# A change to a kernel

A Trainium2 kernel in raw Bass. Each change is traced through the code before it is run; then its result is given, and at the end why.

## The inputs

From the reference program:

~~~python
D_MODEL = 2048
BATCH = 1
SEQ = 256
DEPTH = 1
CHUNK = 64
MIX_WIDTH = D_MODEL
POOL_WIDTH = MIX_WIDTH // 2
POOL_WINDOWS = (2, 4, 8, 16)
POOL_GROUP = POOL_WIDTH // len(POOL_WINDOWS)
HGRN_WIDTH = MIX_WIDTH - POOL_WIDTH
HGRN_HEAD_DIM = 128
HGRN_HEADS = HGRN_WIDTH // HGRN_HEAD_DIM
IN_WIDTH = POOL_WIDTH + 4 * HGRN_WIDTH
D_FF = 4 * D_MODEL
EPS = 1e-6
GRID_W = 64
CTX_LEN = 256
N_MIXERS = 3
N_MOD = 6
NEG_INF = -1e30
D_FF_2 = 5632
FFN_CONV = 3
CHUNK_2 = 128
A_WIDTH = 2 * D_MODEL
A_GROUPS = 16
NA_HEADS = 16
NA_HEAD_DIM = D_MODEL // NA_HEADS
NA_KH_MAX = 8
NA_KW = 16
RNN_WIDTH = D_MODEL
RNN_HEADS = 16
RNN_HEAD_DIM = RNN_WIDTH // RNN_HEADS
RNN_CONV = 4
RG_C = 8.0
N_A_LAYERS = (DEPTH + N_MIXERS - 1) // N_MIXERS
N_B_LAYERS = (DEPTH + N_MIXERS - 2) // N_MIXERS
N_C_LAYERS = (DEPTH + N_MIXERS - 3) // N_MIXERS
_drawn_inputs = setup_inputs
def setup_inputs(seed=0):
    out = dict(first_inputs(seed))
    for name, value in second_inputs(seed + 1).items():
        if name != "x":
            out[name + "_2"] = value
    return out
def setup_inputs(seed=0):
    import zlib
    import numpy as np
    out = dict(_drawn_inputs(seed))
    spreads = {}
    factors = {'pool_b': 4.947,
     'ada_b_2': 2.673,
     'ffn_conv_b_2': 7.666,
     'a_g_v_2': 3.61,
     'a_b_s_2': 2.764}
    for name, (base, spread) in spreads.items():
        noise = np.random.default_rng([zlib.crc32(name.encode()), seed]).standard_normal(out[name].shape)
        drawn = base * np.exp(spread * noise) if base else spread * noise
        out[name] = jnp.asarray(drawn.astype(out[name].dtype))
    for name, factor in factors.items():
        out[name] = (out[name] * factor).astype(out[name].dtype)
    return out
~~~

## The kernel

This version passes the check below. Parts that the changes do not touch are left out, as marked.

~~~python
import concourse.bass as bass
from concourse import mybir
from contextlib import ExitStack
F32 = mybir.dt.float32
F32R = mybir.dt.float32r
I32 = mybir.dt.int32
ACT = mybir.ActivationFunctionType
ALU = mybir.AluOpType
AX = mybir.AxisListType
P = 128
T = 256
D = 2048
KT = D // P
NC = 512
MT = NC // P
UK = 2
UW = UK * NC
RING = 4
# ... lines 19 to 22 left out
HEADS = 8
HD = 128
POOLT = 8
WINDOWS = (2, 4, 8, 16)
PAD = 16
# ... lines 28 to 32 left out
G_MLP = 14
G_AV = G_MLP + 32
G_AU = G_AV + 8
G_FF = G_AU + 16
# ... lines 37 to 44 left out
H_A, H_F = 16, 24
S_X, S_MIX, S_X1, S_MLP, S_X2, S_ATT, S_END = range(7)
SQ_MIX, SQ_MLP = 4, 16
ROW_MIX, ROW_MLP, ROW_END, ROW_GATE, ROW_GATE2 = range(5)
def first_unit(j):
    return j * GU if j <= G_DT else G_DT * GU + (j - G_DT) * DTU
# ... lines 51 to 57 left out
def build(nc, xt, wstream, astream, cT, adab, gains, rows, gvrow, cwp, bsp, wsT, poolw, poolp, lbl, masks, corr,
          eye_in, out):
    ctx = ExitStack()
    with ctx:
        ctx.enter_context(nc.sbuf_tensor("slab", [P, SPAN // 4], F32))
# ... lines 63 to 69 left out
        def place(name, offset, shape, dt=F32):
            return nc.alloc_sbuf_tensor_at(name, shape, dt, offset=offset)
        sem = lambda n: ctx.enter_context(nc.semaphore(n))
        KB = 1024
        raw = place("raw", region(16 * KB), [P, RING, UW])
        whi = place("whi", region(16 * KB), [P, RING, UW], F32R)
        wlo = place("wlo", region(16 * KB), [P, RING, UW], F32R)
        xs = place("xs", region(32 * KB), [P, KT, 2 * T], F32R)
        o_hs = region(32 * KB)
        hs = place("hs", o_hs, [P, KT, 2 * T], F32R)
        x = place("x", region(16 * KB), [P, 2, D])
        o_v = region(32 * KB)
        o_out = region(16 * KB)
        o_ada = region(16 * KB)
# ... lines 84 to 89 stand in the diff
        wide = place("wide", o_vs, [P, 2 * NC])
        vs = place("vs", o_vs, [P, 2, NC])
        acc = place("acc", o_out, [P, 2, D])
        ws = place("ws", o_out, [P, 16, P])
# ... lines 94 to 103 left out
        fg = place("fg", o_v, [P, HEADS, T])
        sgt = place("sgt", o_v, [P, 2, HEADS * HD])
        qq = place("qq", o_v + 8 * KB, [P, HEADS, T])
        mixf = place("mixf", o_v + 8 * KB, [P, HEADS, T])
        vv = place("vv", o_v + 16 * KB, [P, 2, HEADS * HD])
# ... lines 109 to 115 left out
        PW = PAD + T
        uu = place("uu", o_out, [P, POOLT, PW])
# ... lines 118 to 127 left out
        gain = place("gain", region(4 * 64), [P, 4, KT])
        cw = place("cw", region(2 * FF2T * 4 * 4), [P, 2 * FF2T, 4])
        bs = place("bs", region(64), [P, 16])
        ab = place("ab", region(4 * 64), [P, 4, KT])
        mod = place("mod", region(4 * 64), [P, 4, KT])
        sc_c = place("sc_c", region(64), [P, KT])
        geff = place("geff", region(64), [P, KT])
        asum = place("asum", region(64), [P, KT])
        eye = place("eye", region(512), [P, P])
        ones = place("ones", region(512), [P, P])
# ... lines 138 to 142 left out
        ssq = place("ssq", region(7 * 32), [P, 7, 2, 4])
        var = place("var", region(64), [P, 7, 2])
        sd = place("sd", region(64), [P, 7, 2])
        rs = place("rs", region(64), [P, 7, 2])
# ... lines 147 to 153 left out
        cf = place("cf", o_vs + 3 * KB + 512, [P, KT])
        bank = [ctx.enter_context(nc.psum_tensor(f"bank{i}", [P, NC], F32)) for i in range(4)]
        mis = [ctx.enter_context(nc.psum_tensor(f"mis{i}", [P, NC], F32)) for i in range(4)]
# ... lines 157 to 162 stand in the diff
        gv_arrived = sem("gv_arrived")
        row_arrived = [sem(f"row_arrived{i}") for i in range(5)]
        out_sent = sem("out_sent")
        hi_ready = sem("hi_ready")
        lo_ready = sem("lo_ready")
        unit_used = sem("unit_used")
        bank_free = sem("bank_free")
# ... lines 170 to 189 left out
        var_ready = sem("var_ready")
        sd_ready = sem("sd_ready")
        rs_ready = sem("rs_ready")
# ... lines 193 to 198 stand in the diff
        mix_hi = sem("mix_hi")
        mix_lo = sem("mix_lo")
        h_sg = sem("h_sg")
# ... lines 202 to 222 left out
        ms_ready = sem("ms_ready")
# ... lines 224 to 238 left out
        def tiles(ap):
            return ap.rearrange("p (a t) -> p a t", a=2)
        def evac_at(j):
            return G_OUT * GU + 12 if j == G_OUT else first_unit(j) + units_of(j)
        block = ctx.enter_context(nc.Block())
        @block.sync
        def _(sp):
            def unit(n):
                if n >= RING:
                    sp.wait_ge(lo_ready, n - RING + 1)
                sp.dma_start(raw[:, n % RING, :], wstream[n:n + 1, :, :].rearrange("o p w -> p (o w)")
                             ).then_inc(raw_arrived[n % RING], 16)
            def ada(k):
                if k >= 2:
                    sp.wait_ge(ada_used, k - 1)
                sp.dma_start(aring[:, k % 2, :], astream[k:k + 1, :, :].rearrange("o p w -> p (o w)")
                             ).then_inc(ada_arrived[k % 2], 16)
            def row(r, dst):
                sp.dma_start(dst[:, :], rows[r:r + 1, :].to_broadcast([P, D])).then_inc(row_arrived[r], 16)
            def spatial_part(g):
# ... lines 259 to 272 stand in the diff
                unit(n)
                m = n - RING
                j, i = (m // GU, m % GU) if m < G_DT * GU else (G_DT, GU)
                if n == 78:
                    sp.wait_ge(h_sc, 18)
                    sp.wait_ge(p_d, 1)
                    row(ROW_MIX, gmix)
                if n == G_MLP * GU + RING:
                    sp.wait_ge(mix_lo, 8)
# ... lines 282 to 286 left out
                if n == (G_AV + 2) * GU:
                    sp.wait_ge(xs_lo, 24)
# ... lines 289 to 293 left out
                if G_AU <= j < G_FF and (j - G_AU) % 8 < 4 and i == 3 and g < 7:
                    sp.wait_ge(vs_ready, g + 1)
# ... lines 296 to 300 left out
            sp.wait_ge(out_act, 1)
            sp.dma_start(out[:, 0, 0:3 * NC], acc[:, 0, 0:3 * NC]).then_inc(out_sent, 16)
            sp.wait_ge(out_dve, 1)
            sp.dma_start(out[:, :, 3 * NC:], acc[:, :, 3 * NC:]).then_inc(out_sent, 16)
            sp.wait_ge(out_dve, 2)
            sp.dma_start(out[:, 1, 0:3 * NC], acc[:, 1, 0:3 * NC]).then_inc(out_sent, 16)
            sp.wait_ge(out_sent, 48)
        @block.tensor
        def _(pe):
            def feature_unit(kt0, n, first, last, pb):
                pe.wait_ge(lo_ready, n + 1)
                slot = n % RING
                for k in range(UK):
                    for m in range(MT):
# ... lines 315 to 321 left out
                        mm = pe.matmul(o, wlo[:, slot, c], h, start=False, stop=sp_, skip_group_check=True)
                mm.then_inc(unit_used, 1)
            def token_unit(src, kt0, n, first, last, pb):
                pe.wait_ge(lo_ready, n + 1)
                slot = n % RING
                for k in range(UK):
                    c = slice(k * NC, (k + 1) * NC)
                    for b in range(2):
# ... lines 330 to 334 left out
                        mm = pe.matmul(o, h, wlo[:, slot, c], start=False, stop=last and k == UK - 1)
                mm.then_inc(unit_used, 1)
            def group(j, src, token=True, wait=None, between=None):
                n, units = first_unit(j), units_of(j)
                if j >= 2:
                    pe.wait_ge(bank_free, 2 * j - 2)
                for u in range(units):
                    if wait:
                        pe.wait_ge(*wait(u))
                    if token:
                        token_unit(src, UK * u, n + u, u == 0, u == units - 1, 2 * (j % 2))
                    else:
                        feature_unit(UK * u, n + u, u == 0, u == units - 1, 2 * (j % 2))
# ... lines 348 to 360 stand in the diff
                        mm = pe.transpose(o, src, eye[:, :])
                mm.then_inc(xt_done, 1)
            def normed(z):
                def wait(u):
                    return xs_lo, 8 * z + u + 1
# ... lines 366 to 374 left out
            def hidden_to_features(hg, pair):
                pe.wait_ge(tok_ready, hg + 1)
                for m in range(MT):
                    for b in range(2):
                        mm = pe.transpose(mis[pair + m // 2][:, (m % 2) * T + b * P:(m % 2) * T + (b + 1) * P],
                                          t1[:, b, m * P:(m + 1) * P], eye[:, :])
                    if m % 2:
                        mm.then_inc(tr_done, 1)
            def ada_columns(c0):
                for c in range(c0, c0 + 8):
                    mm = pe.transpose(mis[c // MT][:, (c % MT) * P:(c % MT + 1) * P], aacc[:, c * P:(c + 1) * P],
                                      eye[:, :])
                mm.then_inc(ada_sum, 1)
            def ada_row(v):
                pe.wait_ge(ada_used, (v + 1) * ADA_PER_VEC)
                for c in range(4):
                    mm = pe.matmul(mis[c][:, :], ones[:, :], aacc[:, c * NC:(c + 1) * NC], start=True, stop=True)
                mm.then_inc(ada_sum, 2)
            def level(hf, l):
# ... lines 394 to 398 left out
                if LEVELS[l] == 128:
                    for h in range(4):
                        mm = pe.matmul(b[:, h * P:(h + 1) * P], kl[:, i, h * T:h * T + P],
                                       qe[:, i, h * P:(h + 1) * P], start=True, stop=True)
                else:
                    for s in range(8):
                        h, tt = s // 2, s % 2
                        mm = pe.matmul(b[:, s * 64:(s + 1) * 64],
                                       kl[:, i, h * T + tt * P:h * T + (tt + 1) * P],
                                       qe[:, i, s * 64:(s + 1) * 64], start=True, stop=True)
                mm.then_inc(h_sc, 1)
            def diagonal(hf):
# ... lines 411 to 413 left out
                for s in range(8):
                    h, tt = s // 2, s % 2
                    mm = pe.matmul(mis[2 + tt][:, h * P:(h + 1) * P], kk[:, h * T + tt * P:h * T + (tt + 1) * P],
                                   qq[:, 4 * hf + h, tt * P:(tt + 1) * P], start=True, stop=True)
                mm.then_inc(h_sc, 1)
            def weigh():
                pe.wait_ge(h_evac, half_level(1, len(LEVELS)) + 1)
                pe.wait_ge(bank_free, 12)
                for hh in range(HEADS):
# ... lines 423 to 427 left out
                    mm = pe.matmul(mis[2 + hf][:, c], sc[:, hf, 1, h, :], v[1], start=False, stop=True)
                mm.then_inc(h_o, 1)
            def pool():
                pe.wait_ge(p_d, 1)
                pe.wait_ge(h_oc, 1)
                for e in range(POOLT):
                    for k in range(2):
                        mm = pe.matmul(mis[e // 2][:, (e % 2) * T:(e % 2 + 1) * T],
                                       pw[:, 2 * (e // 2) + k, (e % 2) * P:(e % 2 + 1) * P],
                                       uu[:, 2 * (e // 2) + k, PAD:], start=k == 0, stop=k == 1)
                mm.then_inc(p_mm, 1)
            def heads_to_features(hf):
                pe.wait_ge(h_y, hf + 1)
                pe.wait_ge(mix_t, 4)
                for hh in range(4 * hf, 4 * hf + 4):
                    for b in range(2):
                        mm = pe.transpose(mis[hh // 2][:, (hh % 2) * T + b * P:(hh % 2) * T + (b + 1) * P],
# ... lines 445 to 452 stand in the diff
                work[(2 + (l + 5) // 8, (l + 5) % 8)] = (0, l)
                work[(4 + (l + 5) // 8, (l + 5) % 8)] = (1, l)
            for j in range(G_OUT):
# ... lines 456 to 461 stand in the diff
                    if (j, u) == (6, 1):
                        weigh()
                    if (j, u) == (8, 5):
# ... lines 465 to 467 left out
                group(j, xs, token=j in (4, 5, 8, 9), wait=normed(0), between=between)
            for i in range(2 * GU):
                g, u = i // (GU // 2) % 2, i % (GU // 2) + i // GU * (GU // 2)
                if u == 0:
                    pe.wait_ge(bank_free, 2 * (G_OUT + g) - 2)
# ... lines 473 to 480 left out
            for q in range(4):
                for p in range(4):
# ... lines 483 to 492 left out
                    group(j, xs, wait=normed(1), between=between)
# ... lines 494 to 513 left out
            def spatial(g):
# ... lines 515 to 517 left out
                for b in range(2):
                    for s in range(2):
                        mm = pe.matmul(mis[b][:, s * T:(s + 1) * T], ws[:, 2 * g + s, :], vs[:, b, s * T:(s + 1) * T],
# ... lines 521 to 546 left out
            for c in range(3):
                ups = 8 if c < 2 else 6
                for p in range(ups):
                    group(G_FF + 12 * c + p, xs, token=False, wait=normed(3),
# ... lines 551 to 554 left out
        def _(act):
# ... lines 556 to 563 left out
            def square_sum(dst, src, total):
                if squares[0]:
                    act.wait_ge(sq_step, squares[0])
                squares[0] += 1
                act.activation(dst, src, ACT.Square, accum_out=total).then_inc(sq_step, 1)
            def split(n):
                if n >= UNITS:
                    return
                slot = n % RING
                act.wait_ge(raw_arrived[slot], 16 * (n // RING + 1))
                if n >= RING:
                    act.wait_ge(unit_used, n - RING + 1)
                act.activation(whi[:, slot, :], raw[:, slot, :], ACT.Copy).then_inc(hi_ready, 1)
            def body(j, evac, after=None, done=0, last=True):
                units = units_of(j)
                for i in range(units):
                    if i == units - 1 and evac:
                        evac()
                    if i >= done and (last or i < units - 1):
                        split(first_unit(j) + RING + i)
                    if after:
                        after(i)
            def sqrt_table():
                act.activation(cell(), one[:, :], ACT.Sqrt)
            def sums_read(s):
                act.activation(cell(), one[:, :], ACT.Copy).then_inc(ss_ready, 1)
            def root(s):
                act.wait_ge(var_ready, s + 1)
                act.activation(sd[:, s, :], var[:, s, :], ACT.Sqrt, bias=eps[:, :], scale=1.0 / D
                               ).then_inc(sd_ready, 1)
            def feature_tmp(z, i):
                act.wait_ge(xt_done, 8 * z + i + 1)
                if i >= 2:
# ... lines 597 to 617 stand in the diff
                    if first:
                        first(i)
                    if 2 <= i < 2 + RING:
                        split(first_unit(j) + RING + i - 2)
            def hidden_hi(hg, tile, pair):
                for m in range(2):
# ... lines 624 to 633 stand in the diff
                    act.wait_ge(h_ff, 1)
                act.activation(sgf[:, :], fg[:, 4 * hf:4 * hf + 4, :], ACT.Sigmoid).then_inc(h_sg, 1)
            def logs(hf):
# ... lines 637 to 643 left out
            def bounds():
                act.activation(sc_c[:, :], cf[:, :], ACT.Sigmoid).then_inc(silu_e, 1)
# ... lines 646 to 652 left out
            def head_roots(hf):
                act.wait_ge(h_ss, hf + 1)
                h4 = slice(4 * hf, 4 * hf + 4)
                act.activation(hv[:, :, h4], hv[:, :, h4], ACT.Sqrt, bias=eps[:, :], scale=1.0 / HD).then_inc(h_sd, 1)
            def mix_pool():
                for i in range(4):
                    act.wait_ge(mix_t, i + 1)
                    act.activation(hs[:, 2 * i:2 * i + 2, 0:T], mixf[:, 2 * i:2 * i + 2, :], ACT.Copy
                                   ).then_inc(mix_hi, 1)
            def mix_heads(i):
                act.wait_ge(h_tr, i + 1)
                for k in range(2):
                    hh = 2 * i + k
                    ins = act.activation(hs[:, 8 + hh, 0:T], mis[i][:, k * T:(k + 1) * T], ACT.Copy,
                                         scale=pp[:, 2, hh:hh + 1])
# ... lines 668 to 691 stand in the diff
                        if l == 0:
                            prep(hf)
                        if l == 1:
                            logs(hf)
                        if 2 <= l <= len(LEVELS) + 1:
                            exps(hf, l - 2)
                    if (j, i) == (6, 3):
                        act.wait_ge(h_o, 1)
                        for c in range(4):
                            ins = act.activation(oo[:, c // 2, (c % 2) * NC:(c % 2 + 1) * NC], mis[c][:, :], ACT.Copy)
                        ins.then_inc(h_oc, 1)
                    if (j, i) == (8, 7):
                        mix_pool()
                    if (j, i) == (9, 1):
                        head_squares(0)
                    if (j, i) == (9, 2):
                        head_roots(0)
                    if (j, i) == (9, 7):
                        mix_heads(0)
                        mix_heads(1)
# ... lines 712 to 726 stand in the diff
                for b in range(2):
                    square_sum(t0[:, b, :], bank[2 * (j % 2) + b][:, :], ssq[:, S_MIX, b, g:g + 1])
                if g == 3:
                    sums_read(S_MIX)
            for g in range(4):
                def after(i, g=g):
                    i += g * GU
                    if i == 0:
                        head_squares(1)
                    if i == 1:
                        head_roots(1)
                    if i == 5:
                        mix_heads(2)
                        mix_heads(3)
                    if i == 11:
                        mix_squares(0)
# ... lines 743 to 749 stand in the diff
            def relu2(j, hg):
                act.wait_ge(unit_used, evac_at(j))
                if hg:
                    act.wait_ge(tr_done, 2 * hg)
                for b in range(2):
                    act.activation(t0[:, b, :], bank[2 * (j % 2) + b][:, :], ACT.Relu, scale=rs[:, S_X1, b:b + 1]
                                   ).then_inc(bank_free, 1)
                for b in range(2):
                    act.wait_ge(bank_free, 2 * j + b + 1)
                    ins = act.activation(t1[:, b, :], t0[:, b, :], ACT.Square)
# ... lines 760 to 766 left out
            for q in range(4):
                for p in range(4):
                    j, hg = G_MLP + 8 * q + p, 4 * q + p
                    def after(i, j=j, p=p, hg=hg):
                        if j == G_MLP and i in (4, 5):
                            x_squares(S_X1, i - 4)
                            if i == 5:
                                sums_read(S_X1)
                        if j == G_MLP and i == 6:
                            root(S_X1)
                            act.wait_ge(rs_ready, S_X1 + 1)
                        if i == 3 and p:
                            hidden_hi(hg - 1, 4 * (p - 1), 2 * ((hg - 1) % 2))
                    body(j, lambda: relu2(j, hg), after=after, done=RING if j == G_MLP else 0)
                for g in range(4):
                    def after(i, q=q, g=g):
                        if i == 3 and g == 0:
                            hidden_hi(4 * q + 3, 12, 2)
                        if q == 3 and g == 3 and i == 5:
                            sqrt_table()
# ... lines 787 to 797 left out
            def gelu_v(j, g):
                act.wait_ge(unit_used, evac_at(j))
                for b in range(2):
                    dst = vtok[:, b, g * NC:(g + 1) * NC]
# ... lines 802 to 822 left out
            for half in range(2):
                for p in range(4):
                    g = 4 * half + p
                    body(G_AU + 8 * half + p, lambda: gelu_u(G_AU + 8 * half + p, g),
                         after=lambda i: hidden_hi(H_A + g - 1, 4 * (p - 1), 2) if i == 3 and p else None)
                for g in range(4):
                    def after(i, g=g):
                        if i == 3 and g == 0:
                            hidden_hi(H_A + 4 * half + 3, 12, 2)
                        if half and g == 3 and i == 5:
                            sqrt_table()
                    body(G_AU + 8 * half + 4 + g, (lambda g=g: gated_squares(S_ATT, g, 0)) if half else None,
                         after=after, last=not (half and g == 3))
# ... lines 836 to 871 left out
                    def after(i, g=g):
                        if c == 2 and g == 3 and i == 2:
                            sqrt_table()
# ... lines 875 to 905 left out
        def _(dve):
# ... lines 907 to 911 left out
            def split(n):
                if n >= UNITS:
                    return
                slot = n % RING
                dve.wait_ge(hi_ready, n + 1)
                dve.tensor_tensor(wlo[:, slot, :], raw[:, slot, :], whi[:, slot, :].bitcast(F32), ALU.subtract
                                  ).then_inc(lo_ready, 1)
            def ada(k):
# ... lines 920 to 926 left out
                dve.scalar_tensor_tensor(out=a, in0=aring[:, k % 2, :], scalar=sc_c[:, kt:kt + 1], in1=a,
                                         op0=ALU.mult, op1=ALU.add).then_inc(ada_used, 1)
            def body(j, evac, after=None, done=0, last=True):
                units = units_of(j)
                for i in range(units):
                    if i == units - 1 and evac:
                        evac()
                    if i >= done and (last or i < units - 1):
                        split(first_unit(j) + RING + i)
                    if (k := ada_tile(j, i)) is not None:
                        ada(k)
                    if after:
                        after(i)
            def ada_take(v):
# ... lines 941 to 945 left out
                dve.tensor_tensor(mod[:, v, :], asum[:, :], ab[:, v, :], ALU.add).then_inc(ada_read, 1)
# ... lines 947 to 953 left out
            def variance(s, w):
                dve.wait_ge(ss_ready, s + 1)
                dve.tensor_reduce(var[:, s, :], ssq[:, s, :, 0:w], AX.X, ALU.add).then_inc(var_ready, 1)
            def inverse(s):
                dve.wait_ge(sd_ready, s + 1)
                dve.reciprocal(rs[:, s, :], sd[:, s, :]).then_inc(rs_ready, 1)
                dve.wait_ge(rs_ready, s + 1)
            def normalised(z, s, i):
                if i >= 3:
                    dve.wait_ge(xt_done, 8 * z + i - 2)
                for b in range(2):
                    ins = dve.tensor_scalar(xn[:, i % 3, b, :], x[:, b, i * T:(i + 1) * T], rs[:, s, b:b + 1], None,
                                            ALU.mult)
                ins.then_inc(xn_ready, 1)
            def normed_sum(s, c, w):
                for b in range(2):
                    o = x[:, b, c:c + w]
                    ins = dve.scalar_tensor_tensor(out=o, in0=acc[:, b, c:c + w], scalar=rs[:, s, b:b + 1], in1=o,
                                                   op0=ALU.mult, op1=ALU.add)
                return ins
            def features_lo(z, i):
# ... lines 975 to 987 stand in the diff
                        split(first_unit(j) + RING + i - 2)
            def hidden_lo(hg, tile, pair):
                for m in range(2):
                    dve.wait_ge(hid_hi, 2 * hg + m + 1)
                    c = slice(tile + 2 * m, tile + 2 * m + 2)
                    dve.tensor_tensor(hs[:, c, T:2 * T], tiles(mis[pair + m][:, :]), hs[:, c, 0:T].bitcast(F32),
                                      ALU.subtract).then_inc(hid_lo, 1)
            def prep(hf):
# ... lines 996 to 998 left out
                link(dve.tensor_scalar(kk[:, :], sgf[:, :], -1.0, 1.0, ALU.mult, ALU.add))
# ... lines 1000 to 1015 left out
            def operands(hf, l):
# ... lines 1017 to 1023 left out
                dve.tensor_tensor(qe[:, i % 2, :].rearrange("p (n m) -> p n m", m=m), halves(qh, m)[:, :, 1, :], e[:, 1],
                                  ALU.mult).then_inc(h_ops, 1)
# ... lines 1026 to 1082 left out
            def gate_heads(hf):
                c = slice(hf * NC, (hf + 1) * NC)
                dve.wait_ge(bank_free, 2 * (8 + hf) + 2)
                dve.wait_ge(h_oc, 1)
                dve.tensor_tensor(oo[:, :, c], oo[:, :, c], sgt[:, :, c], ALU.mult).then_inc(h_og, 1)
# ... lines 1088 to 1109 left out
            def bounds():
                dve.wait_ge(mix_arrived, 16 * 5)
                link(dve.tensor_tensor(lbm[:, :], lb2[:, 0, :], lb2[:, 1, :], ALU.max))
                link(dve.tensor_tensor(lb2[:, 0, :], lb2[:, 0, :], lbm[:, :], ALU.subtract))
                dve.tensor_tensor(lb2[:, 1, :], lb2[:, 1, :], lbm[:, :], ALU.subtract).then_inc(lb_s, 1)
                dve.wait_ge(silu_e, 1)
                link(dve.tensor_tensor(sc_c[:, :], sc_c[:, :], cf[:, :], ALU.mult))
# ... lines 1117 to 1119 left out
                link(dve.tensor_tensor(lbt[:, :], lb2[:, 0, :], lbm[:, :], ALU.mult))
                link(dve.tensor_scalar(oml[:, :], lbt[:, :], -1.0, 1.0, ALU.mult, ALU.add))
            dve.memset(ones[:, :], 1.0)
            dve.memset(eps[:, :], EPS)
            dve.memset(one[:, :], 1.0).then_inc(cst, 1)
# ... lines 1125 to 1136 stand in the diff
                        l = (j - j0) * 8 + i
                        if l == 0:
                            prep(hf)
                        if l == 1:
                            sums(hf)
                        if 2 <= l <= len(LEVELS) + 1:
# ... lines 1143 to 1148 stand in the diff
                        dve.wait_ge(h_sc, 18)
                        dve.memset(uu[:, :, 0:PAD], 0.0)
                        link(dve.memset(sa[:, :, 0:PAD], 0.0))
                        dve.memset(sb_[:, :, 0:PAD], 0.0).then_inc(ms_ready, 1)
                    if (j, i) in ((8, 0), (8, 1), (8, 2)):
                        pooled(i)
                    if (j, i) == (8, 7):
                        pool_out()
                    if (j, i) == (9, 0):
                        pool_lo()
                        gate_heads(0)
                    if (j, i) == (9, 1):
                        head_sums(0)
                    if (j, i) == (9, 2):
                        norm_heads(0)
# ... lines 1164 to 1170 stand in the diff
                    dve.wait_ge(sq_step, SQ_MIX + 2 * g + b + 1)
                    dve.tensor_tensor(acc[:, b, g * NC:(g + 1) * NC], bank[2 * (j % 2) + b][:, :],
                                      gmix[:, g * NC:(g + 1) * NC], ALU.mult).then_inc(bank_free, 1)
            for g in range(4):
                def after(i, g=g):
                    i += g * GU
                    if i == 0:
                        gate_heads(1)
                        head_sums(1)
                    if i == 1:
                        norm_heads(1)
                    if i == 5:
                        heads_lo(2)
                        heads_lo(3)
                    if i == 11:
                        dve.wait_ge(row_arrived[ROW_MIX], 16)
                        take_mix(0)
                body(G_OUT + g, (lambda g=g: take_mix(g)) if g else None, after=after, last=g < 3)
            variance(S_MIX, 4)
# ... lines 1190 to 1196 stand in the diff
                dve.wait_ge(unit_used, evac_at(j))
                for b in range(2):
                    o = acc[:, b, g * NC:(g + 1) * NC]
                    if q:
                        ins = dve.tensor_tensor(o, bank[2 * (j % 2) + b][:, :], o, ALU.add)
                    else:
                        ins = dve.tensor_copy(o, bank[2 * (j % 2) + b][:, :])
                    ins.then_inc(bank_free, 1)
            def take_mlp(j, g):
                dve.wait_ge(unit_used, evac_at(j))
                for b in range(2):
                    o = acc[:, b, g * NC:(g + 1) * NC]
                    dve.tensor_tensor(o, bank[2 * (j % 2) + b][:, :], o, ALU.add).then_inc(y_ready, 1)
                for b in range(2):
                    o = acc[:, b, g * NC:(g + 1) * NC]
                    dve.wait_ge(sq_step, SQ_MLP + 2 * g + b + 1)
                    dve.tensor_tensor(o, o, gmlp[:, g * NC:(g + 1) * NC], ALU.mult).then_inc(bank_free, 1)
            for q in range(4):
                for p in range(4):
                    j, hg = G_MLP + 8 * q + p, 4 * q + p
                    def after(i, j=j, p=p, hg=hg):
                        if j == G_MLP and i == 5:
                            variance(S_X1, 2)
                        if j == G_MLP and i == 6:
                            inverse(S_X1)
                        if i == 3 and p:
                            hidden_lo(hg - 1, 4 * (p - 1), 2 * ((hg - 1) % 2))
                    body(j, None, after=after, done=RING if j == G_MLP else 0)
                for g in range(4):
                    j = G_MLP + 8 * q + 4 + g
                    def after(i, q=q, g=g):
                        if i == 3 and g == 0:
                            hidden_lo(4 * q + 3, 12, 2)
                        if g == 3 and i == 5:
                            ada_take(q)
                            if q == 3:
                                dve.wait_ge(ada_read, 4)
                                dve.wait_ge(row_arrived[ROW_MLP], 16)
                                dve.scalar_tensor_tensor(out=geff[:, :], in0=mod[:, 1, :], scalar=1.0, in1=gain[:, 2, :],
                                                         op0=ALU.add, op1=ALU.mult)
# ... lines 1237 to 1240 left out
            dve.wait_ge(bank_free, 2 * G_AV)
# ... lines 1242 to 1249 left out
            features(2, lambda i: normalised(2, S_X2, i), G_AV,
                     first=lambda i: split(first_unit(G_AV) + RING - 1) if i == 0 else None)
# ... lines 1252 to 1290 left out
                    def after(i, p=p, g=g):
                        if i == 0:
                            scaled_v(g)
                        if i == 1 and not g:
                            gate_take(4, gate2, ROW_GATE)
                        if i == 3 and p:
                            hidden_lo(H_A + g - 1, 4 * (p - 1), 2)
# ... lines 1298 to 1300 left out
                    def after(i, g=g):
                        if i == 3 and g == 0:
                            hidden_lo(H_A + 4 * half + 3, 12, 2)
                        if half == 0 and g == 3 and i == 7:
                            gate_take(5, gate5, ROW_GATE2)
# ... lines 1306 to 1354 left out
                    def after(i, g=g):
                        if c == 2 and g and i == 1:
                            dve.wait_ge(gx_ready, 8 + 2 * g)
                            for b in range(2):
                                k = slice((g - 1) * NC, g * NC)
                                dve.tensor_tensor(acc[:, b, k], x[:, b, k], gend[:, k], ALU.mult)
# ... lines 1361 to 1405 left out
    adab = get("ada_b_2")[0].reshape(6, D)
    def cols(v):
        return v.reshape(-1, P).T
    gains = np.stack([cols(get("norm_mix_pre")[0]), cols(get("norm_mlp_pre")[0]), cols(get("norm_g_2")[0, 0]),
                      cols(get("norm_g_2")[0, 1])], axis=1)
    rows = np.stack([get("norm_mix_post")[0], get("norm_mlp_post")[0], get("final_g_2"), adab[2], adab[5]])
    cw = np.stack([cols(get("ffn_conv_w_2")[0, i]) for i in range(3)] + [cols(get("ffn_conv_b_2")[0])], axis=2)
# ... lines 1413 to 1445 left out
        args.append(nc.dram_tensor(name, a.shape, mybir.dt.from_np(a.dtype), kind="ExternalInput").ap())
# ... lines 1447 to 1450 left out
~~~

## The check

Each version is built for the chip and then run in the instruction-level simulator with its race detector on. The run must end, and the outputs must be finite and agree with the reference within bounds. A version can fail by a data race, a semaphore race, a deadlock, NaN or inf, wrong values, a read of memory that it has not written, or a refusal by the build. The simulator fills memory that was never written with NaN and refuses most reads of bytes that still belong to an earlier tile.

## Change 1, to the kernel above

~~~diff
--- before.py
+++ after.py
@@ -84,6 +84,8 @@
         o_vs = region(4 * KB)
         o_t = region(10 * KB)
         xn = place("xn", o_t, [P, 3, 2, T])
+        rsw = place("rsw", o_t, [P, 2, P])
+        rsb = place("rsb", o_t + KB, [P, T])
         t0 = place("t0", o_t + 2 * KB, [P, 2, NC])
         t1 = place("t1", o_t + 6 * KB, [P, 2, NC])
         gvb = place("gvb", o_t, [P, NC])
@@ -157,6 +159,7 @@
         raw_arrived = [sem(f"raw_arrived{i}") for i in range(RING)]
         ada_arrived = [sem(f"ada_arrived{i}") for i in range(2)]
         x_arrived = [sem(f"x_arrived{i}") for i in range(4)]
+        first_arrived = sem("first_arrived")
         par_arrived = sem("par_arrived")
         mix_arrived = sem("mix_arrived")
         ws_arrived = sem("ws_arrived")
@@ -193,6 +196,9 @@
         xn_ready = sem("xn_ready")
         xt_done = sem("xt_done")
         tm_ready = sem("tm_ready")
+        rsw_ready = sem("rsw_ready")
+        rsb_made = sem("rsb_made")
+        rsb_ready = sem("rsb_ready")
         xs_hi = sem("xs_hi")
         xs_lo = sem("xs_lo")
         mix_t = sem("mix_t")
@@ -259,14 +265,20 @@
                 sp.dma_start(ws[:, 2 * g:2 * g + 2, :], wsT[:, 2 * g:2 * g + 2, :]).then_inc(ws_arrived, 16)
             def gv_part(g):
                 sp.dma_start(gvb[:, :], gvrow[0:1, g * NC:(g + 1) * NC].to_broadcast([P, NC])).then_inc(gv_arrived, 16)
-            for i in range(4):
-                b, h = i % 2, i // 2
-                sp.dma_start(x[:, b, h * 1024:(h + 1) * 1024], xt[:, b, h * 1024:(h + 1) * 1024]
-                             ).then_inc(x_arrived[i], 16)
-            for dst, src in ((gain, gains), (cf, cT), (eye, eye_in), (cw, cwp), (ab, adab), (bs, bsp)):
+            def x_half(h):
+                for b in range(2):
+                    sp.dma_start(x[:, b, h * 1024:(h + 1) * 1024], xt[:, b, h * 1024:(h + 1) * 1024]
+                                 ).then_inc(x_arrived[2 * h + b], 16)
+            for dst, src in ((eye, eye_in), (gain, gains)):
+                sp.dma_start(dst[:], src).then_inc(first_arrived, 16)
+            x_half(0)
+            unit(0)
+            unit(1)
+            x_half(1)
+            for n in range(2, RING):
+                unit(n)
+            for dst, src in ((cf, cT), (cw, cwp), (ab, adab), (bs, bsp)):
                 sp.dma_start(dst[:], src).then_inc(par_arrived, 16)
-            for n in range(RING):
-                unit(n)
             for dst, src in ((pw, poolw), (pp, poolp), (lb2, lbl), (mk, masks), (cor, corr)):
                 sp.dma_start(dst[:], src).then_inc(mix_arrived, 16)
             for n in range(RING, UNITS):
@@ -348,13 +360,19 @@
                     if between:
                         between(u)
             def to_features(z, i):
-                pe.wait_ge(xn_ready, 8 * z + i + 1)
-                if i >= 4:
-                    pe.wait_ge(tm_ready, 8 * z + i - 3)
+                if z == 0:
+                    for b in range(2):
+                        pe.wait_ge(x_arrived[2 * (i // 4) + b], 16)
+                else:
+                    pe.wait_ge(xn_ready, 8 * (z - 1) + i + 1)
+                if i >= 4 and z < 2:
+                    pe.wait_ge(xs_lo, 8 * z + i - 3)
+                elif i >= 4:
+                    pe.wait_ge(tm_ready, 8 * (z - 2) + i - 3)
                 for k in range(2):
                     for b in range(2):
                         o = mis[i % 4][:, k * T + b * P:k * T + (b + 1) * P]
-                        if z == 1:
+                        if z < 2:
                             src = x[:, b, (2 * i + k) * P:(2 * i + k + 1) * P]
                         else:
                             src = xn[:, i % 3, b, k * P:(k + 1) * P]
@@ -445,8 +463,13 @@
                                           oo[:, b, hh * P:(hh + 1) * P], eye[:, :])
                     if hh % 2:
                         mm.then_inc(h_tr, 1)
+            def rs_row():
+                pe.wait_ge(rsw_ready, 1)
+                for b in range(2):
+                    mm = pe.matmul(mis[3][:, b * P:(b + 1) * P], rsw[:, b, :], eye[:, :], start=True, stop=True)
+                mm.then_inc(rsb_made, 1)
             pe.wait_ge(cst, 1)
-            pe.wait_ge(par_arrived, 16 * 6)
+            pe.wait_ge(first_arrived, 32)
             enter(0)
             work = {}
             for l in range(9):
@@ -456,6 +479,8 @@
                 def between(u, j=j):
                     if j == 0:
                         entering(0)(u)
+                        if u == 7:
+                            rs_row()
                     if (j, u) in work:
                         hf, l = work[(j, u)]
                         level(hf, l) if l < len(LEVELS) else diagonal(hf)
@@ -597,21 +622,26 @@
                     act.wait_ge(xs_lo, 8 * z + i - 1)
                 for k in range(2):
                     t = 2 * i + k
-                    src, dst = mis[i % 4][:, k * T:(k + 1) * T], t1[:, i % 2, k * T:(k + 1) * T]
-                    if z == 0:
-                        ins = act.activation(dst, src, ACT.Copy, scale=gain[:, 0, t:t + 1])
-                    elif z == 1:
-                        ins = act.activation(dst, src, ACT.Copy, scale=gain[:, 1, t:t + 1])
-                    else:
-                        ins = act.activation(dst, src, ACT.Identity, scale=geff[:, t:t + 1],
-                                             bias=mod[:, 2 * (z - 2), t:t + 1])
+                    ins = act.activation(t1[:, i % 2, k * T:(k + 1) * T], mis[i % 4][:, k * T:(k + 1) * T], ACT.Identity,
+                                         scale=geff[:, t:t + 1], bias=mod[:, 2 * (z - 2), t:t + 1])
                 ins.then_inc(tm_ready, 1)
+            def scaled_features(z, j, after):
+                for i in range(8):
+                    act.wait_ge(xt_done, 8 * z + i + 1)
+                    for k in range(2):
+                        t = 2 * i + k
+                        ins = act.activation(xs[:, t, 0:T], mis[i % 4][:, k * T:(k + 1) * T], ACT.Copy,
+                                             scale=gain[:, z, t:t + 1])
+                    ins.then_inc(xs_hi, 1)
+                    after(i)
+                    if 2 <= i < 2 + RING:
+                        split(first_unit(j) + RING + i - 2)
             def features(z, j, first=None):
                 feature_tmp(z, 0)
                 for i in range(8):
                     if 0 < i < 7:
                         feature_tmp(z, i + 1)
-                    act.wait_ge(tm_ready, 8 * z + i + 1)
+                    act.wait_ge(tm_ready, 8 * (z - 2) + i + 1)
                     act.activation(xs[:, 2 * i:2 * i + 2, 0:T], tiles(t1[:, i % 2, :]), ACT.Copy).then_inc(xs_hi, 1)
                     if i == 0:
                         feature_tmp(z, 1)
@@ -624,10 +654,6 @@
                     act.wait_ge(tr_done, 2 * hg + m + 1)
                     act.activation(hs[:, tile + 2 * m:tile + 2 * m + 2, 0:T], tiles(mis[pair + m][:, :]), ACT.Copy
                                    ).then_inc(hid_hi, 1)
-            def copy_out(dst, j):
-                act.wait_ge(unit_used, evac_at(j))
-                for b in range(2):
-                    act.activation(dst(b), bank[2 * (j % 2) + b][:, :], ACT.Copy).then_inc(bank_free, 1)
             def prep(hf):
                 act.wait_ge(bank_free, 4 * hf + 4)
                 if hf:
@@ -668,24 +694,29 @@
                 ins.then_inc(mix_hi, 1)
             act.wait_ge(cst, 1)
             sqrt_table()
-            for i in range(4):
-                act.wait_ge(x_arrived[i], 16)
-                b, h = i % 2, i // 2
-                square_sum(t0[:, :, :].rearrange("p b c -> p (b c)"), x[:, b, h * 1024:(h + 1) * 1024],
-                           ssq[:, S_X, b, h:h + 1])
-            sums_read(S_X)
+            def first_pass(i):
+                if i < 3:
+                    split(1 + i)
+                else:
+                    q = i - 3
+                    if q < 4:
+                        act.wait_ge(x_arrived[q], 16)
+                        b, h = q % 2, q // 2
+                        square_sum(t0[:, :, :].rearrange("p b c -> p (b c)"), x[:, b, h * 1024:(h + 1) * 1024],
+                                   ssq[:, S_X, b, h:h + 1])
+                    if q == 3:
+                        sums_read(S_X)
+            act.wait_ge(first_arrived, 32)
             split(0)
-            root(S_X)
-            split(1)
-            act.wait_ge(par_arrived, 16 * 6)
-            features(0, 0, first=lambda i: split(2 + i) if i < 2 else None)
-            dsts = [lambda b: fg[:, 2 * b:2 * b + 2, :], lambda b: qq[:, 2 * b:2 * b + 2, :],
-                    lambda b: fg[:, 4 + 2 * b:6 + 2 * b, :], lambda b: qq[:, 4 + 2 * b:6 + 2 * b, :],
-                    lambda b: vv[:, b, 0:NC], lambda b: vv[:, b, NC:2 * NC],
-                    lambda b: uu[:, 2 * b:2 * b + 2, PAD:], lambda b: uu[:, 4 + 2 * b:6 + 2 * b, PAD:]]
+            scaled_features(0, 0, first_pass)
             for j in range(G_OUT):
                 def after(i, j=j):
+                    if (j, i) == (0, 4):
+                        root(S_X)
                     if (j, i) == (1, 0):
+                        act.wait_ge(par_arrived, 16 * 4)
+                        act.wait_ge(rsb_made, 1)
+                        act.activation(rsb[:, :], mis[3][:, 0:T], ACT.Copy).then_inc(rsb_ready, 1)
                         bounds()
                     for hf, j0 in ((0, 2), (1, 4)):
                         l = (j - j0) * 8 + i
@@ -712,15 +743,16 @@
                 def evac(j=j):
                     if j >= 8:
                         act.wait_ge(h_ff, 2)
-                        act.wait_ge(unit_used, evac_at(j))
-                        for b in range(2):
-                            act.activation(sgt[:, b, (j - 8) * NC:(j - 7) * NC], bank[2 * (j % 2) + b][:, :],
-                                           ACT.Sigmoid).then_inc(bank_free, 1)
-                        return
-                    if j == 6:
-                        act.wait_ge(ms_ready, 1)
-                    copy_out(dsts[j], j)
-                body(j, evac, after=after, done=RING if j == 0 else 0)
+                        dst, kind = sgt[:, :, (j - 8) * NC:(j - 7) * NC], ACT.Sigmoid
+                    else:
+                        dst, kind = vv[:, :, (j - 4) * NC:(j - 3) * NC], ACT.Copy
+                    act.wait_ge(rs_ready, S_X + 1)
+                    act.wait_ge(bank_free, 2 * j)
+                    act.wait_ge(unit_used, evac_at(j))
+                    for b in range(2):
+                        act.activation(dst[:, b, :], bank[2 * (j % 2) + b][:, :], kind, scale=rs[:, S_X, b:b + 1]
+                                       ).then_inc(bank_free, 1)
+                body(j, evac if j in (4, 5, 8, 9) else None, after=after, done=RING if j == 0 else 0)
             def mix_squares(g):
                 j = G_OUT + g
                 act.wait_ge(unit_used, evac_at(j))
@@ -743,7 +775,7 @@
                 body(G_OUT + g, (lambda g=g: mix_squares(g)) if g else None, after=after, last=g < 3)
             root(S_MIX)
             split(first_unit(G_MLP) + RING - 1)
-            features(1, G_MLP)
+            scaled_features(1, G_MLP, lambda i: None)
             def x_squares(s, h):
                 for b in range(2):
                     square_sum(wide[:, :], x[:, b, h * 1024:(h + 1) * 1024], ssq[:, s, b, h:h + 1])
@@ -975,13 +1007,21 @@
                 dve.wait_ge(xs_hi, 8 * z + i + 1)
                 dve.tensor_tensor(xs[:, 2 * i:2 * i + 2, T:2 * T], tiles(t1[:, i % 2, :]),
                                   xs[:, 2 * i:2 * i + 2, 0:T].bitcast(F32), ALU.subtract).then_inc(xs_lo, 1)
+            def scaled_lo(z, i):
+                dve.wait_ge(xs_hi, 8 * z + i + 1)
+                for k in range(2):
+                    t = 2 * i + k
+                    ins = dve.scalar_tensor_tensor(out=xs[:, t, T:2 * T], in0=mis[i % 4][:, k * T:(k + 1) * T],
+                                                   scalar=gain[:, z, t:t + 1], in1=xs[:, t, 0:T].bitcast(F32),
+                                                   op0=ALU.mult, op1=ALU.subtract)
+                ins.then_inc(xs_lo, 1)
             def features(z, piece, j, first=None):
                 for i in range(3):
                     piece(i)
                 for i in range(8):
                     if first:
                         first(i)
-                    features_lo(z, i)
+                    (scaled_lo if z < 2 else features_lo)(z, i)
                     if i + 3 < 8:
                         piece(i + 3)
                     if 2 <= i < 2 + RING:
@@ -1125,12 +1165,19 @@
             dve.memset(kl[:, :, :], 0.0)
             dve.memset(ones128[:, :], 1.0)
             link(dve.memset(sc[:, :, :, :, :], 0.0))
-            variance(S_X, 2)
+            dve.wait_ge(first_arrived, 32)
             split(0)
-            for i in range(4):
-                dve.wait_ge(x_arrived[i], 16)
-            inverse(S_X)
-            features(0, lambda i: normalised(0, S_X, i), 0, first=lambda i: split(1 + i) if i < 3 else None)
+            features(0, lambda i: None, 0, first=lambda i: split(i) if 0 < i < 4 else None)
+            dsts = {0: lambda b: fg[:, 2 * b:2 * b + 2, :], 1: lambda b: qq[:, 2 * b:2 * b + 2, :],
+                    2: lambda b: fg[:, 4 + 2 * b:6 + 2 * b, :], 3: lambda b: qq[:, 4 + 2 * b:6 + 2 * b, :],
+                    6: lambda b: uu[:, 2 * b:2 * b + 2, PAD:], 7: lambda b: uu[:, 4 + 2 * b:6 + 2 * b, PAD:]}
+            def scaled_out(j):
+                dve.wait_ge(rsb_ready, 1)
+                dve.wait_ge(bank_free, 2 * j)
+                dve.wait_ge(unit_used, evac_at(j))
+                f = rsb[:, :].rearrange("p (o t) -> p o t", o=1).to_broadcast([P, 2, T])
+                for b in range(2):
+                    dve.tensor_tensor(dsts[j](b), tiles(bank[2 * (j % 2) + b][:, :]), f, ALU.mult).then_inc(bank_free, 1)
             for j in range(G_OUT):
                 def after(i, j=j):
                     for hf, j0 in ((0, 2), (1, 4)):
@@ -1143,6 +1190,15 @@
                             operands(hf, l - 2)
                         if 4 <= l <= len(LEVELS) + 4:
                             keep(hf, l - 4)
+                    if (j, i) == (0, 3):
+                        variance(S_X, 2)
+                    if (j, i) == (0, 5):
+                        inverse(S_X)
+                        for b in range(2):
+                            ins = dve.tensor_scalar(rsw[:, b, :], ones[:, :], rs[:, S_X, b:b + 1], None, ALU.mult)
+                        ins.then_inc(rsw_ready, 1)
+                    if j < 4 and i == 7:
+                        scaled_out(j)
                     if (j, i) == (1, 0):
                         bounds()
                     if (j, i) == (6, 0):
@@ -1164,7 +1220,7 @@
                     if (j, i) == (9, 7):
                         heads_lo(0)
                         heads_lo(1)
-                body(j, None, after=after, done=RING if j == 0 else 0)
+                body(j, (lambda j=j: scaled_out(j)) if j in (6, 7) else None, after=after, done=RING if j == 0 else 0)
             def take_mix(g):
                 j = G_OUT + g
                 for b in range(2):
@@ -1190,7 +1246,9 @@
             inverse(S_MIX)
             dve.wait_ge(bank_free, 2 * G_MLP)
             def joined(i):
-                if i % 2 == 0:
+                if i < 2:
+                    normed_sum(S_MIX, i * T, T).then_inc(xn_ready, 1)
+                elif i % 2 == 0:
                     normed_sum(S_MIX, i * T, NC).then_inc(xn_ready, 2)
             features(1, joined, G_MLP, first=lambda i: split(first_unit(G_MLP) + RING - 1) if i == 0 else None)
             def add_up(j, q, g):
~~~

### Trace

1. Diff in order.
- Places `rsw` (1 KiB at `o_t`) and `rsb` (1 KiB at `o_t + KB`).
- Adds semaphores `first_arrived`, `rsw_ready`, `rsb_made`, `rsb_ready`.
- SP: eye and gain first, then x halves interleaved with units 0 to 3; `par_arrived` now counts four DMAs.
- PE: `to_features` takes x directly for z=0 and z=1, with new `xn_ready`, `xs_lo` and `tm_ready` counts. `rs_row` writes `mis[3]` at (0,7).
- ACT: `scaled_features`, `first_pass`, root at (0,4), rsb copy at (1,0), evacuations only for j = 4, 5, 8, 9 with scale `rs`.
- DVE: `scaled_lo`, new `features(0, ...)` with another `first`, `scaled_out` for j = 0 to 3, 6, 7, and statistics at (0,3) and (0,5).
- `joined` is split into two pieces of T, then pieces of NC.

2. Placement. `rsw` covers `o_t` to +1 KiB, `rsb` +1 to +2 KiB, and `t0` starts at +2 KiB, so the squares written into `t0` miss both. `xn` and `gvb` overlap them but are used from z=2 and later, after `scaled_out(7)`. Tiles of lines 94 to 103 and 109 to 115 are left out.

3. DMA counts. Eye and gain give `first_arrived` 32; PE, ACT and DVE wait for 32. cf, cw, ab and bs give 64, and ACT waits `16 * 4` before `bounds()`. DVE reads cf behind `silu_e`. Closed for the printed readers.

4. Transposes. For z=0, i=4 waits `xs_lo` 1, so `scaled_lo(0,0)` has read `mis[0]`. For i=7 the wait is 4, and for z=1, i=4 it is 9. z=1 waits `xn_ready` 1 to 8; `joined` yields 1, 1, 2, 2, 2 = 8. z=2 then waits 9 and up, and `tm_ready` starts from zero there. All agree. `joined(0)` covers columns 0 to 255, `joined(1)` 256 to 511, `joined(2)` 512 to 1023.

5. `scaled_lo` computes gain * mis - hi, with in0 in PSUM and in1 in SBUF, so only one tensor input is in PSUM. ACT finishes both columns before `xs_hi`, so ACT and DVE do not read that bank together.

6. ACT split order for z=0: `split(0)`; `first_pass(0)` gives 1, `first_pass(1)` gives 2, `first_pass(2)` gives 3, then in the same trip `2 <= i` gives `split(0 + 4 + 0)` = 4. Trips 3, 4, 5 give 5, 6, 7. The order is 0,1,2,3,4,5,6,7, matching `hi_ready`.

7. DVE split order. `split(0)`, then `features(0, ..., first=lambda i: split(i) if 0 < i < 4 else None)`.
- i=0: no split; `scaled_lo(0)`.
- i=1: `split(1)`; `scaled_lo(1)`.
- i=2: `split(2)`; `scaled_lo(2)`; then `split(first_unit(j) + RING + i - 2)` = `split(4)`.
- i=3: `split(3)`; `scaled_lo(3)`; `split(5)`.
The order is 0,1,2,4,3,5,6,7. The removed form `split(1 + i) if i < 3` gave 1, 2, 3 before 4. So `lo_ready` reaches 4 when unit 4 is split, with unit 3 still unsplit.

8. Does `split(4)` really run there, or block? It waits `hi_ready` 5. ACT's `split(4)` waits `raw_arrived[0]` 32 and `unit_used` 1. SP's `unit(4)` waits `lo_ready` 1, given by `split(0)`. PE's unit 0 waits `lo_ready` 1 and `xs_lo` 1. Neither needs unit 3 of DVE, so it runs.

9. Who is misled by `lo_ready` 4? PE's unit 3 waits `lo_ready` 4, but its group wait `normed(0)` also asks `xs_lo` 3+1 = 4, given by `scaled_lo(3)`, which DVE executes after `split(3)`. PE is covered. Overwriting `wlo[0]` in `split(4)` is covered by `unit_used` 1 through `hi_ready`.

10. SP is the other user: `if n >= RING: sp.wait_ge(lo_ready, n - RING + 1)`. For n=7 it waits `lo_ready` 4, then writes `raw[:, 3, :]` by DMA. The waits of SP for n = 4, 5, 6 are 1, 2, 3; the other printed waits concern n = 78 and later. At `lo_ready` = 4 the finished splits are 0, 1, 2, 4. `split(3)` has yet to do `raw[:, 3, :] - whi[:, 3, :]`. The DMA of unit 7 into slot 3 and this read have no ordering semaphore between them. ACT's read of `raw[3]` is ordered, since `hi_ready` 5 comes after it; the DVE read is not. A wait further along, `raw_arrived[3]`, orders only the later ACT split of unit 7.

11. Could a different path order them? `split(3)` waits only `hi_ready` 4. `lo_ready` 5, which is the true completion of `split(3)`, is asked for only by `unit(8)`. So this is an SBUF data race between a DMA write and a VectorE read. The Trainium skill's SBUF page says the DMA and engine sides have separate ports; nothing there orders them. In time the DMA has a roughly 2 µs fixed cost, so values may survive, but the race detector goes by ordering.

12. Remaining places. `rs_row` at (0,7) follows `xs_lo` 8, so `mis[3]` is free; rsw.T @ eye puts rs[n] in column n. `scaled_out(0)` at DVE (0,7) needs `rsb_ready`, set by ACT at (1,0) after `split(12)`, which needs `unit_used` 9. Group 1 has no bank wait and `lo_ready` 9 came at DVE (0,4), so there is no cycle. ACT root at (0,4) follows variance at (0,3), and inverse at (0,5) follows root.

13. In groups 0 to 9 `bank_free` now comes from two engines, but each evacuation there waits `bank_free` 2*j first, so the counts stay in order. ACT's dropped `ms_ready` wait is replaced by DVE's own order: the memset after `h_sc` 18 is at (6,0), before `scaled_out(6)`. Token groups 4, 5, 8, 9 use the per-partition `rs`, feature groups use `rsb`; the mathematics holds.

14. Weighing: everything else printed closes, while step 10 leaves the unit 7 DMA into `raw` slot 3 unordered with DVE `split(3)`, on every schedule and near the start. The forecast is a data race.

Verdict before the run: it fails with a data race (chance of passing: 4 in 100).

### Result

The version failed with a data race.

~~~text
RaceCondition: Single-core race (core 0)
WRITE(raw_49) without proper synchronization with prior op READ(raw_49) which is DVE instruction #17, but this WRITE is only synchronized with DVE instructions through #16. The current op is SDMA packets on HWDGE queue of SP (qSPDynamicHW) engines 0,1,2,3,4,5,6,7,8,9,10,11,12,13,14,15 (#22 on engine 0).
Prior Instruction I-20836 : DVE TensorTensor wait:S[hi_ready]>=4 out=[dt.float32r@wlo_51_set+3072:[[4096, 128], [1, 1024]]] in=[dt.float32@raw_49_set+3072:[[4096, 128], [1, 1024]], dt.float32@whi_50_set+3072:[[4096, 128], [1, 1024]]] op=AluOpType.subtract  update:S[lo_ready]++1
Current Instruction I-153 :  SP DMACopy wait:S[lo_ready]>=4 out=[dt.float32@raw_49_set+3072:[[4096, 128], [1, 1024]]] in=[dt.float32@wstream_set+917504:[[1024, 128], [1, 1024]]] queue=qSPDynamicHW mode=Copy oob_is_err=True cce_op=AluOpType.bypass single_packet=False ant_dge_precooked=True  update:S[raw_arrived3]+=16
~~~

## Trying a fix

Steps 7 and 10 of the trace found this. READ DVE #17 is `split(3)`, waiting `hi_ready` 4; WRITE I-153 is SP's `unit(7)` into slot 3 (+3072), waiting `lo_ready` 4. `split(i) if 0 < i < 4` places unit 3 behind unit 4.

~~~diff
--- before.py
+++ after.py
@@ -1168,5 +1168,5 @@
             dve.wait_ge(first_arrived, 32)
             split(0)
-            features(0, lambda i: None, 0, first=lambda i: split(i) if 0 < i < 4 else None)
+            features(0, lambda i: None, 0, first=lambda i: split(1 + i) if i < 3 else None)
             dsts = {0: lambda b: fg[:, 2 * b:2 * b + 2, :], 1: lambda b: qq[:, 2 * b:2 * b + 2, :],
                     2: lambda b: fg[:, 4 + 2 * b:6 + 2 * b, :], 3: lambda b: qq[:, 4 + 2 * b:6 + 2 * b, :],
~~~

DVE now splits 0 to 7 in order, so `lo_ready` 4 includes unit 3's read. Each trip waits for ACT's `split(1 + i)`, issued after `xs_hi` i + 1. The first three transposes need no `xs_lo` and units 1 to 3 need no `lo_ready`, so no cycle appears. Every count stays. The remaining risk is a second fault in left-out tiles near `o_t` or left-out waits, now reachable because the run gets past this early race. Chance of passing: 75 in 100.

The patched version passed the check.

The run confirms the order fault and that nothing further shows in the check; the patched version was not run on a chip. It cures the fault and keeps the rest of the change. `split(1 + i)` now precedes `scaled_lo(i)`, so DVE can no longer issue `scaled_lo(0)` before `hi_ready` 2. The forecast's "units 1 to 3 need no `lo_ready`" holds for SP's DMAs; PE waits for it. No other printed place shows the slip.

## Why change 1 failed

The deciding rule is in the code: `lo_ready` is a count, so a wait for n + 1 covers unit n only if unit n is among the first n + 1 splits. The removed line, `split(1 + i) if i < 3`, kept the units in order, which makes this true of every unit, and so protected slot 3.

A chip could be harmed too (not run). No semaphore holds the DMA back until `split(3)` has read the slot. The Trainium skill's DMA page gives about 0.6 µs to first byte, and its VectorE formula gives about 1.2 µs for this 1024-column fp32 subtract.

The trace in hindsight. The forecast before the first run was right, by the right cause. Steps 7 and 10 decided it, and both hold.

Step 11 is false in "is asked for only by `unit(8)`". PE's unit 4 also waits `lo_ready` n + 1 = 5, though that does not order SP's `unit(7)`.

Step 11's "roughly 2 µs fixed cost, so values may survive" is weak support. The Trainium skill puts most of that cost in the completion receipt, after the bytes move.

Step 2 rested partly on left-out placements, and step 8 on the unprinted body of `enter`, which PE runs before unit 0. The patched version keeps the `rsw`/`rsb` row, `scaled_out` and the new transpose waits, so the check found no fault in what steps 2, 4, 12 and 13 pass as sound.

To carry over. When a change moves the calls that increment a counting semaphore between hooks of a loop that makes such calls itself, write out the merged order by unit number. Test every wait that takes the count as a particular unit's completion, the DMA refill of the ring included.
